# A change to a kernel

A Trainium2 kernel in raw Bass. Each change is traced through the code before it is run; then its result is given, and at the end why.

## The inputs

From the reference program:

~~~python
D_MODEL = 1024
BATCH = 1
SEQ = 512
DEPTH = 2
CONF_WIDTH = 512
CONF_KERNEL = 31
SC_WIDTH = 512
SC_KERNEL = 3
MLA_HEADS = 8
QK_NOPE = 64
QK_ROPE = 32
V_HEAD = 64
Q_LORA = 384
KV_LORA = 256
MLA_WIDTH = MLA_HEADS * V_HEAD
ROPE_THETA = 10000.0
Q_BLOCK = 128
N_BRANCH = 3
LN_EPS = 1e-5
RMS_EPS = 1e-6
DEEPNORM_ALPHA = (2 * DEPTH) ** 0.25
DEEPNORM_BETA = (8 * DEPTH) ** -0.25
ADA_SCALE = 0.5
IN_SIZES = (2 * CONF_WIDTH, CONF_WIDTH, 3 * SC_WIDTH, SC_WIDTH, Q_LORA, KV_LORA, QK_ROPE, MLA_WIDTH, N_BRANCH * D_MODEL)
D_IN = 2 * CONF_WIDTH + CONF_WIDTH + 3 * SC_WIDTH + SC_WIDTH + Q_LORA + KV_LORA + QK_ROPE + MLA_WIDTH + N_BRANCH * D_MODEL
CTX_LEN = 256
GRID_W = 64
N_MIXERS = 2
EXPAND = 2
D_INNER = EXPAND * D_MODEL
MLSTM_HEADS = 4
MLSTM_HEAD_DIM = D_INNER // MLSTM_HEADS
CHUNK = 64
CONV_K = 3
FOURIER_GROUPS = 8
FOURIER_GROUP_DIM = D_INNER // FOURIER_GROUPS
N_MLSTM_LAYERS = (DEPTH + 1) // 2
N_FOURIER_LAYERS = DEPTH // 2
EPS = 1e-6
H = MLSTM_HEADS
def setup_inputs(seed=0):
    out = dict(first_inputs(seed))
    for name, value in second_inputs(seed + 1).items():
        if name != "x":
            out[name + "_2"] = value
    return out
def setup_inputs(seed=0):
    import zlib
    import numpy as np
    out = dict(_drawn_inputs(seed))
    spreads = {}
    factors = {'b_ada': 8.0,
     'conv_a_w': 2.808,
     'conv_a_b': 8.0,
     'ln_a_g': 8.0,
     'ln_a_b': 8.0,
     'q_norm_g': 8.0,
     'kv_norm_g': 8.0,
     'w_uq': 8.0,
     'w_ukv': 4.372,
     'w_c_out': 4.558,
     'm_conv_b_2': 3.446,
     'm_b_i_2': 8.0}
    for name, (base, spread) in spreads.items():
        noise = np.random.default_rng([zlib.crc32(name.encode()), seed]).standard_normal(out[name].shape)
        drawn = base * np.exp(spread * noise) if base else spread * noise
        out[name] = __import__('jax').numpy.asarray(drawn.astype(out[name].dtype))
    for name, factor in factors.items():
        out[name] = (out[name] * factor).astype(out[name].dtype)
    return out
~~~

## The kernel

This version passes the check below. Parts that the changes do not touch are left out, as marked.

~~~python
from contextlib import ExitStack
import numpy as np
import concourse.bass as bass
from concourse import mybir
F32 = mybir.dt.float32
F32R = mybir.dt.float32r
I32 = mybir.dt.int32
ACT = mybir.ActivationFunctionType
ALU = mybir.AluOpType
AX = mybir.AxisListType.X
D = 1024
KT = D // 128
S = 512
# ... lines 14 to 22 left out
SM_SCALE = (NOPE + ROPE) ** -0.5
# ... lines 24 to 31 left out
FG = 8
FD = E2 // FG
# ... lines 34 to 37 left out
RING = 3
Q_BANK = (4, 5, 0, 1)
KV_BANK = (3, 6)
U_TMP = (0, 1, 3)
ADA_PARTS = 3 * D // S
# ... lines 43 to 51 left out
FIRST_VEC = _at = 3 * KT
# ... lines 53 to 65 left out
NVEC = _at
# ... lines 67 to 80 left out
def program(nc, io, known):
    ctx = ExitStack()
    with ctx:
# ... lines 84 to 91 left out
        R_H, R_U, R_W = 0, 16 * KB, 48 * KB
        R_ADA, R_L, R_B = 84 * KB, 92 * KB, 122 * KB
        R_T, R_Q, R_V, R_C = 138 * KB, 148 * KB, 180 * KB, 196 * KB
        T = 2 * KB
        x = at(R_H, [128, KT, S])
        uH, uL = at(R_U, [128, KT, S], F32R), at(R_U + 16 * KB, [128, KT, S], F32R)
        w_raw = [at(R_W + 4 * KB * i, [128, BLK]) for i in range(RING)]
        w_hi = [at(R_W + 4 * KB * (RING + i), [128, BLK], F32R) for i in range(RING)]
        w_lo = [at(R_W + 4 * KB * (2 * RING + i), [128, BLK], F32R) for i in range(RING)]
        ADA_RING = 8
        ada_raw = [at(o, [128, S]) for o in (R_ADA, R_ADA + T, R_T + 3 * T, R_T + 4 * T, *(R_Q + (6 + i) * T for i in range(2)),
                                             *(R_Q + (14 + i) * T for i in range(2)))]
        W_ADA = 256
        SHIFT, SCALE = 0, 1
# ... lines 106 to 112 stand in the diff
        def raw_of(b): return own_raw[b] if b in own_raw else w_raw[b % RING]
        def hi_of(b): return own_hi[b] if b in own_hi else w_hi[b % RING]
        def lo_of(b): return own_lo[b] if b in own_lo else w_lo[b % RING]
        q_lat, kv_lat = at(R_L, [128, 3, S]), at(R_L + 3 * T, [128, 2, S])
        qnH, qnL = at(R_L + 5 * T, [128, 3, S], F32R), at(R_L + 8 * T, [128, 3, S], F32R)
        knH, knL = at(R_L + 11 * T, [128, 2, S], F32R), at(R_L + 13 * T, [128, 2, S], F32R)
        PA = TAPS_A - 1
# ... lines 120 to 124 left out
        tmp = [at(R_T + T * i, [128, S]) for i in range(5)]
# ... lines 126 to 136 left out
        vec = at(R_C + 2 * T, [128, NVEC])
# ... lines 138 to 142 left out
        ada = at(o_small + 384, [128, 5, 3 * KT])
        o_small += 384 + 480 + 32
        eps_ln, eps_rms = at(o_small, [128, 1]), at(o_small + 32, [128, 1])
        scale1 = at(o_small + 64, [128, 2, KT])
# ... lines 147 to 156 left out
        banks = [ctx.enter_context(nc.psum_tensor(f"bank{i}", [128, 512], F32)) for i in range(8)]
        x_park = nc.dram_tensor("x_park", [KT, 128, S], F32, kind="Internal").ap()
        pe_done, act_done, dve_done = sem("pe_done"), sem("act_done"), sem("dve_done")
        weights_hi, weights_lo = sem("weights_hi"), sem("weights_lo")
        raw_landed = [sem(f"raw_landed{i}") for i in range(RING)]
        ada_landed = [sem(f"ada_landed{i}") for i in range(ADA_RING)]
        shift_landed, scale_landed = ([[sem(f"{n}_landed{g}{half}") for half in range(2)] for g in range(4)] for n in ("shift", "scale"))
        own_landed, first_vec_landed = sem("own_landed"), sem("first_vec_landed")
        ada_sums, ada_taken = sem("ada_sums"), sem("ada_taken")
        c_landed, vec_landed, consts_landed, pos_landed = (sem(f"{n}_landed") for n in ("c", "vec", "consts", "pos"))
        x_landed = [sem(f"x_landed{i}") for i in range(KT)]
# ... lines 168 to 260 left out
        P, A, Dn = cp.when, ca.when, cd.when
        def V(name, l=0, j=0, n=1):
            return vec[:, VEC[name, l] + j:VEC[name, l] + j + n]
# ... lines 264 to 289 left out
        ADA_DONE = [[max(m for m, t in enumerate(tiles) if t == k) for k in range(len(order))] for tiles, order in zip(ADA_TILE, ADA_ORDER)]
# ... lines 291 to 293 left out
        @block.sync
        def _(sp):
            def first_block(b):
                sp.dma_start(raw_of(b)[:], io["blocks"][b]).then_inc(own_landed if b in own_raw else raw_landed[b % RING], 16)
            def first_shift(g, half):
                tiles = io["w_ada"][8 * (g // 2) + 4 * half:8 * (g // 2) + 4 * half + 4].rearrange("t p c -> p t c")
# ... lines 300 to 316 stand in the diff
                sp.wait_ge(weights_lo, b + 1)
                sp.dma_start(w_raw[slot][:], io["blocks"][b + RING]).then_inc(raw_landed[slot], 16)
            def load_product(l, k):
                n = ADA_BEFORE[l] + k
                sp.dma_start(ada_raw[n % ADA_RING][:], io["w_ada"][ADA_ORDER[l][k]]).then_inc(ada_landed[n % ADA_RING], 16)
            def load_products(l, at):
                if at == ADA_FIRST:
                    sp.wait_ge(pe_done, P(l, "s", len(UNITS) - 1))
# ... lines 325 to 327 left out
                for k in range(len(ADA_ORDER[l]) - ADA_RING):
                    if at == ADA_AT[l][ADA_DONE[l][k]] + 1:
                        sp.wait_ge(ada_sums, len(ADA_PRODUCTS[0]) * l + ADA_DONE[l][k] + 1)
                        load_product(l, k + ADA_RING)
            for l in range(L1):
# ... lines 333 to 336 left out
                with sp.Fori(first // RING if l else 2, (first + ADA_FIRST) // RING) as i:
# ... lines 338 to 342 left out
            for n, source in enumerate(A_SOURCE):
                b = BASE_A - RING + n
                sp.wait_ge(weights_lo, b + 1)
                sp.dma_start(w_raw[b % RING][:], io["blocks"][source]).then_inc(raw_landed[b % RING], 16)
            with sp.Fori(BASE_B // RING - 1, NBLOCKS // RING - 1) as i:
# ... lines 348 to 350 left out
        def _(pool):
# ... lines 352 to 365 left out
            for b in range(B_UKV(0)):
                pool.wait_ge(weights_hi, b + 1)
                for i in range(0, BLK, POOL_PIECE):
                    part = slice(i, i + POOL_PIECE)
                    low = pool.tensor_tensor(lo_of(b)[:, part], raw_of(b)[:, part], hi_of(b)[:, part].bitcast(F32), ALU.subtract)
# ... lines 371 to 397 left out
        def _(act):
            split = [0]
            def split_to(n):
                while split[0] < min(n, NBLOCKS):
                    b = split[0]
                    if b in own_raw:
                        act.wait_ge(own_landed, 16)
                    elif b % RING == 0 and b:
                        act.wait_ge(raw_landed[0], 16 * (b // RING))
                    else:
                        act.wait_ge(raw_landed[b % RING], 16 * (b // RING + 1))
                    if b - RING == AB["gates", 0]:
                        act.wait_ge(dve_done, Dn("gate_w", 0))
                    elif b >= 2 * RING:
                        act.wait_ge(pe_done, P("block", b - (2 * RING if b < 3 * RING else RING)))
                    if b in UKV_BLOCKS:
                        act.activation(w_hi[b % RING][:].rearrange("p (t h c) -> p t h c", t=2, h=HEADS),
                                       by_head(w_raw[b % RING]).rearrange("p h t c -> p t h c"), ACT.Copy).then_inc(weights_hi, 1)
# ... lines 416 to 460 stand in the diff
                act.wait_ge(dve_done, Dn(l, "x_norm", j))
                act.activation(x[:, j, :], x[:, j, :], ACT.Identity, bias=V("ln_b", l, j)).then_inc(act_done, a(l, "y", j))
            def u_high(l, j):
                act.wait_ge(dve_done, Dn(l, "u", j))
                if j == 0:
                    act.wait_ge(pe_done, P("block", B_Y(l - 1) + 35))
                act.activation(uH[:, j, :], tmp[U_TMP[j % 3]][:], ACT.Identity, bias=scale1[:, 1, j:j + 1]).then_inc(act_done, a(l, "uH", j))
            def norm_squares(tiles, js, cols, label, tmp=tmp, ready=None):
                for j in js:
# ... lines 470 to 474 left out
                    act.activation(tmp[j % n][:, 0:cols], tiles[:, j, :], ACT.Square).then_inc(act_done, a(*label, "sq", j))
# ... lines 476 to 481 left out
            def norm_std(cols, n, label, tmp=tmp, bank=3):
# ... lines 483 to 485 left out
                act.activation(tmp[2][:, 0:cols], banks[bank][:, 0:cols], ACT.Sqrt, bias=eps_rms[:], scale=1.0 / (128 * n))\
                    .then_inc(act_done, a(*label, "std"))
            def norm_high(hi, j, cols, shift, label, tmp=tmp):
                act.wait_ge(dve_done, Dn(*label, "scaled", j))
                act.activation(hi[:, j, :], tmp[3 + j % 2][:, 0:cols], ACT.Identity, bias=shift).then_inc(act_done, a(*label, "uH", j))
            def x_source(l, i): return io["x"][i] if l == 0 else x_park[i]
            for l in range(L1):
# ... lines 493 to 498 left out
                def evac(dst, bank, label, step, func=ACT.Copy, **kw):
                    act.wait_ge(pe_done, P(*label))
                    act.activation(dst, bank, func, **kw).then_inc(act_done, a(*label))
                    if step is not None:
                        split_to(step + 1 + RING)
                def square(dst, src, label, j, free):
                    if free is not None:
                        act.wait_ge(pe_done, P(*free))
                    act.wait_ge(act_done, A(l, label, j))
                    act.activation(dst, src, ACT.Square).then_inc(act_done, a(l, label + "_sq", j))
                for j in range(3):
                    made_ahead = l and j == 1
                    evac(q_lat[:, j, :], banks[(0, 1, 4)[j]][:], (l, "q_lat", j), B_QL(l) + j if l and j != 1 else None)
                    if made_ahead:
                        for i in range(KT):
# ... lines 514 to 523 stand in the diff
                    act.wait_ge(dve_done, Dn("rope_angle"))
                    act.activation(rope[64:128, :], tmp[4][64:128, :], ACT.Sin).then_inc(act_done, a("rope_sin"))
                    root_ahead()
                    split_to(2 * RING + 1)
                act.wait_ge(pe_done, P(l, "q_sq", 2))
                act.activation(tmp[2][:, 0:128], banks[2][:, 0:128], ACT.Sqrt, bias=eps_rms[:], scale=1.0 / QL).then_inc(act_done, a(l, "q_std"))
                if l:
                    park_layer(l - 1)
                evac(kv_lat[:, 1, :], banks[6][:], (l, "kv_lat", 1), None)
                for j in range(2):
                    square(tmp[j % 2][:], kv_lat[:, j, :], "kv_lat", j, None)
                for j in range(3):
                    act.wait_ge(dve_done, Dn(l, "qn", j))
                    act.activation(qnH[:, j, :], q_lat[:, j, :], ACT.Copy).then_inc(act_done, a(l, "qnH", j))
                split_to(B_KVL(l) + 2 + RING)
                act.wait_ge(pe_done, P(l, "kv_sq", 1))
                act.activation(tmp[0][:], banks[2][:], ACT.Sqrt, bias=eps_rms[:], scale=1.0 / KVL).then_inc(act_done, a(l, "kv_std"))
                act.wait_ge(pe_done, P(l, "k_rope"))
                split_to(B_KR(l) + 1 + RING)
                for h in range(HEADS):
                    evac(qf[0:NOPE, h, :], banks[Q_BANK[h % 4]][0:NOPE, :], (l, "q", h), None)
                    if h in (2, 4):
                        split_to(B_UQ(l) + RING + h // 2)
# ... lines 547 to 550 left out
                for h in range(HEADS):
# ... lines 552 to 554 left out
                    if h == 3:
                        split_to(B_UQ(l) + RING + 3)
                for t in range(4):
                    evac(v_tok[:, t, :], banks[KV_BANK[t % 2]][:], (l, "v", t), None)
                split_to(B_UKV(l) + 2 + RING)
                unit, scored = [0], [0]
                def exp_unit():
# ... lines 562 to 570 left out
                    act.activation(prob[:, u % 2, 0:n], banks[3 + u % 2][:, 0:n], ACT.Exp, bias=nb[:, u % 2:u % 2 + 1],
                                   scale=SM_SCALE, accum_out=rs[:, u % 4:u % 4 + 1]).then_inc(act_done, a(l, "exp", u))
# ... lines 573 to 601 left out
                for j in range(NA):
                    def mid(j=j):
# ... lines 604 to 606 left out
                        act.activation(tmp[j % 2][:], banks[0][:], ACT.Tanh, scale=0.5).then_inc(act_done, a(l, "a2", j))
                        split_to(B_A(l) + 2 * j + 1 + RING)
                    units(2 * j, mid)
                    def mid(j=j):
                        act.wait_ge(pe_done, P(l, "a1", j))
                        split_to(B_A(l) + 2 * j + 2 + RING)
                    units(2 * j + 1, mid)
                for j in range(NA):
                    for k, name in enumerate(("xb", "gc", "gb", "bg")):
                        def mid(j=j, k=k, name=name):
# ... lines 617 to 621 left out
                            if name == "bg":
# ... lines 623 to 626 left out
                                act.activation(tmp[0][:], banks[k % 2][:], ACT.Tanh, scale=0.5).then_inc(act_done, a(l, "bg", j))
                            split_to(B_B(l) + 4 * j + k + 1 + RING)
# ... lines 629 to 631 left out
                for j in range(NA):
                    def mid(j=j):
# ... lines 634 to 638 left out
                        act.activation(tmp[0][:], banks[j % 2][:], ACT.Tanh, scale=0.5).then_inc(act_done, a(l, "ag", j))
                        split_to(B_AG(l) + j + 1 + RING)
                    units(24 + j, mid)
                for j in range(NA):
# ... lines 643 to 647 left out
                    act.activation(tmp[0][:], banks[j % 2][:], ACT.Tanh, scale=0.5).then_inc(act_done, a(l, "cg", j))
                    split_to(B_CG(l) + j + 1 + RING)
# ... lines 650 to 654 left out
                    act.activation(cH[:, j, :], tmp[1][:], ACT.Copy, scale=0.5).then_inc(act_done, a(l, "cH", j))
                def merge_gate(j, k):
# ... lines 657 to 662 left out
                    act.activation(sig[3 * c + k][:], banks[(3 * c + k) % 2][:], ACT.Tanh, scale=0.5)\
                        .then_inc(act_done, a(l, "mg", j, k))
                    split_to(B_Y(l) + 9 * q + 3 * c + k + 1 + RING)
# ... lines 666 to 674 left out
                act.activation(tmp[2][:, 0:128], banks[3][:, 0:128], ACT.Sqrt, bias=eps_ln[:], scale=1.0 / WA).then_inc(act_done, a(l, "a_std"))
                merge_gate(0, 0)
                merge_gate(0, 1)
                for j in range(NA):
# ... lines 679 to 681 left out
                    act.activation(a_acc[:, j, :], a_acc[:, j, :], ACT.Identity, bias=V("ln_a_b", l, j), scale=V("ln_a_g", l, j))\
                        .then_inc(act_done, a(l, "a_affine", j))
                    act.wait_ge(act_done, A(l, "a_affine", j))
                    act.activation(tmp[j % 2][:], a_acc[:, j, :], ACT.Tanh, scale=0.5).then_inc(act_done, a(l, "a_tanh", j))
                merge_gate(0, 2)
                for j in range(NA):
                    act.wait_ge(dve_done, Dn(l, "a_out", j))
                    act.activation(aH[:, j, :], a_acc[:, j, :], ACT.Copy, scale=0.25).then_inc(act_done, a(l, "aH", j))
# ... lines 690 to 695 left out
                for q in range(4):
                    if l == L1 - 1 and q == 1:
                        act.wait_ge(dve_done, Dn(l, "aL", NA - 1))
                        for i in range(KT):
                            act.dma_start(ctx_x[:, i, :], io["ctx"][i]).then_inc(ctx_landed, 16)
# ... lines 701 to 704 left out
                    for c in range(2):
                        for k in range(3):
                            act.wait_ge(pe_done, P(l, "yb", 2 * q + c, k))
                            split_to(B_Y(l) + 9 * q + 6 + (3 * c + k + 1) // 2 + RING)
                        j = 2 * q + c
                        act.wait_ge(dve_done, Dn(l, "m", j))
                        act.activation(mH[:, j, :], sig[3 * c][:], ACT.Copy, scale=0.5).then_inc(act_done, a(l, "mH", j))
                for j in range(KT):
                    act.wait_ge(pe_done, P(l, "wo", j))
                    split_to(B_O(l) + j + 1 + RING)
# ... lines 715 to 728 left out
                    if j in (5, 6):
                        for i in CONTEXT_PART[j]:
                            norm_high(cH2, i, CTX, ada[:, 3, i:i + 1], ("nc",), ctx_tmp)
# ... lines 732 to 738 left out
                if l == L1 - 1:
                    for i in CONTEXT_PART[7]:
                        norm_high(cH2, i, CTX, ada[:, 3, i:i + 1], ("nc",), ctx_tmp)
                act.wait_ge(pe_done, P(l, "x_sq", KT - 1))
                act.activation(tmp[2][:, 0:128], banks[3][:, 0:128], ACT.Sqrt, bias=eps_x[:], scale=1.0 / D).then_inc(act_done, a(l, "x_std"))
            split_to(AB["gates", 0] + 1 + RING)
            for j in range(KT):
# ... lines 746 to 748 left out
                act.activation(sq_t[j % 3][:], x[:, j, :], ACT.Square, bias=V("ln_b", L1 - 1, j)).then_inc(act_done, a("n0", "sq", j))
# ... lines 750 to 752 left out
            for j in range(KT):
                norm_high(uH, j, S, ada[:, 2, j:j + 1], ("n0",))
                if j + KT // 2 < KT:
                    layer_out(L1 - 1, j + KT // 2)
            def xm_out(h, c, middle=None):
# ... lines 758 to 771 left out
                split_to(AB["x", h, c] + 1 + RING)
# ... lines 773 to 839 left out
            for h in range(MH):
# ... lines 841 to 855 left out
                for e in range(NC):
# ... lines 857 to 863 left out
                    if e % 2:
                        split_to(AB["q", h, e // 2] + 1 + RING)
# ... lines 866 to 870 left out
                else:
# ... lines 872 to 875 left out
                    act.dma_start(mask_b[:], io["anticausal"]).then_inc(mask_landed, 16)
                for e in range(NC):
                    act.wait_ge(pe_done, P("k", h, e))
                    latents, context = KEY_BANK[e % 2]
                    act.activation(kH[:, e, CTX:], banks[latents][:], ACT.Copy, scale=DH ** -0.5).then_inc(act_done, a("kH", h, e))
                    act.activation(kH[:, e, 0:CTX], banks[context][:, 0:CTX], ACT.Copy, scale=DH ** -0.5).then_inc(act_done, a("kcH", h, e))
                    if e % 2:
                        split_to(AB["k", h, e // 2] + 1 + RING)
# ... lines 884 to 888 left out
                if more:
# ... lines 890 to 910 left out
                    if h == 0:
                        split_to(AB["gates", 1] + 1 + RING)
# ... lines 913 to 915 left out
                for i in range(4):
                    score_out(h, i)
                    if i == 0:
# ... lines 919 to 921 left out
                        act.activation(g_e[0:8, :], g_e[0:8, :], ACT.Ln, bias=ones[0:8, 0:1]).then_inc(act_done, a("g_ln"))
# ... lines 923 to 925 left out
            act.activation(m_cols[:, :, 2:4, :], m_cols[:, :, 2:4, :], ACT.Exp, scale=-1.0).then_inc(act_done, a("guard"))
# ... lines 927 to 931 left out
            for h in range(MH):
# ... lines 933 to 938 left out
                def weights_dir(i):
# ... lines 940 to 942 left out
                    for k in range(2):
                        bias = m_cols[:, i, k, 4 * k + h:4 * k + h + 1]
                        act.activation(w_dir[:, k, d0:d1], w_dir[:, k, d0:d1], ACT.Exp, bias=bias).then_inc(act_done, a())
                        spans = [(0, d0)] if k == 0 else [(0, CTX), (d1, SEQ)]
                        for lo, hi in spans:
                            if lo < hi:
                                act.activation(w_dir[:, k, lo:hi], g_row[:, k, lo:hi], ACT.Exp, bias=bias).then_inc(act_done, a())
                    ca.also("w_dir", h, i)
                def values(tiles):
                    for t in tiles:
# ... lines 953 to 956 left out
                def o_tanh(i):
                    act.wait_ge(pe_done, P("o", h, i))
                    act.wait_ge(dve_done, Dn("ya", *divmod(NC * h + i - 1, NC)) if h or i else Dn("m_cols"))
                    act.activation(t2[0][:], banks[0][:], ACT.Tanh, scale=0.5).then_inc(act_done, a("o", h, i))
                    split_to(B_Z(h) + 2 * i + 1 + RING)
                def z_tanh(i):
                    act.wait_ge(pe_done, P("z", h, i))
                    act.activation(t2[1][:], banks[1][:], ACT.Tanh, scale=0.5).then_inc(act_done, a("z", h, i))
                    split_to(B_Z(h) + 2 * i + 2 + RING)
# ... lines 966 to 971 left out
                def y_high(c):
# ... lines 973 to 975 left out
                    act.activation(yH[:, c, :], t2[2 + c % 2][:], ACT.Copy, scale=0.25).then_inc(act_done, a("yH", h, c))
# ... lines 977 to 993 left out
                act.activation(h_sd[:], h_mv[:, :, 1], ACT.Sqrt, bias=eps_rms[:]).then_inc(act_done, a("h_std", h))
# ... lines 995 to 1004 left out
                else:
                    act.wait_ge(pe_done, P("h_t", h, NC - 1))
                    act.dma_start(d_raw[:], io["dft"]).then_inc(dft_landed, 16)
                if h == MH - 1:
                    root_ahead()
                for j in range(KT):
# ... lines 1011 to 1015 left out
                    if j % 2:
                        split_to(B_W(h) + j // 2 + 1 + RING)
# ... lines 1018 to 1021 left out
            for j in range(KT):
                norm_high(uH, j, S, ada[:, 4, j:j + 1], ("n1",))
            def fu_evac(g):
                for c in range(2):
# ... lines 1026 to 1029 left out
                    split_to(B_FU(g) + c + 1 + RING)
# ... lines 1031 to 1036 left out
            def fz_evac(g):
# ... lines 1038 to 1040 left out
                act.activation(f_b[:], banks[5][:, 0:HP], ACT.Copy, scale=V("not_first")).then_inc(act_done, a("f_b", g))
                for c in range(2):
# ... lines 1043 to 1045 left out
                    act.activation(f_s[c][:], banks[c][:], ACT.Tanh, scale=0.5).then_inc(act_done, a("fz", g, c))
                    split_to(B_FZ(g) + c + 1 + RING)
            def fy_high(g):
                for c in range(2):
                    act.wait_ge(dve_done, Dn("fy", g, c))
                    act.activation(fyH[:, 2 * g + c, :], f_s[c][:], ACT.Copy, scale=0.5).then_inc(act_done, a("fyH", g, c))
# ... lines 1052 to 1061 left out
            for j in range(KT):
                act.wait_ge(pe_done, P("f_out", j))
                split_to(B_FO + 2 * j + 2 + RING)
                summed_square(("nf",), f_s, j, Dn("x3", j))
            norm_std(S, KT, ("nf",), (f_s[0], f_s[1], f_rstd))
            for j in range(KT):
                act.wait_ge(dve_done, Dn("out", j))
                act.dma_start(io["out"][j], x[:, j, :]).then_inc(out_stored, 16)
            act.wait_ge(out_stored, 16 * KT)
        @block.vector
        def _(dve):
            def wd(*label):
                dve.wait_ge(dve_done, Dn(*label) if label else cd.n)
            def wa(*label):
                dve.wait_ge(act_done, A(*label))
# ... lines 1077 to 1082 left out
            def low_of(scale, dst, src, hi, *label):
                dve.scalar_tensor_tensor(dst, src, scale, hi.bitcast(F32), ALU.mult, ALU.subtract).then_inc(dve_done, d(*label))
# ... lines 1085 to 1092 left out
            def first_sums(g, kind, tiles):
                acc, first = first_acc[g][kind], 0 if kind == SHIFT else BY_PE[g].stop
                for k in tiles:
                    if kind == SCALE and k in BY_PE[g]:
                        continue
                    if k % 4 == 0 or k == first:
                        dve.wait_ge((shift_landed, scale_landed)[kind][g][k // 4], 16)
                    src, c = ada_first[g][kind][k // 4][:, k % 4, :], c_act[:, k, 0:1]
                    if k == first:
                        dve.tensor_scalar(acc[:], src, c, None, ALU.mult).then_inc(dve_done, d())
                    else:
                        wd()
                        dve.scalar_tensor_tensor(acc[:], src, c, acc[:], ALU.mult, ALU.add).then_inc(dve_done, d())
# ... lines 1106 to 1112 left out
            def ada_folded(row, bias, first, n, slot):
                for m in range(4):
                    part, at = slice(32 * m, 32 * (m + 1)), 16 * slot
                    dve.tensor_tensor(ada[part, row, first:first + n], banks[7][part, at + m:at + 4 * n:4],
                                      V("b_ada", bias, first, n)[part, :], ALU.add).then_inc(dve_done, d())
# ... lines 1118 to 1152 left out
            def rope_angle():
                dve.wait_ge(pos_landed, 16)
                ang, turn = tmp[4][64:128, :], tmp[2][64:128, :]
                dve.tensor_copy(ang, tmp[2][64:128, :].bitcast(I32)).then_inc(dve_done, d())
# ... lines 1157 to 1167 left out
                wd()
                dve.tensor_scalar(ang, ang, r_quarter, None, ALU.add).then_inc(dve_done, d())
                wd()
                dve.tensor_scalar(ang, ang, 3.1415925, -3.1415925, ALU.min, ALU.max).then_inc(dve_done, d("rope_angle"))
            def first_out(g):
                wp("first_columns", g)
                dve.tensor_tensor(ada[:, 0, 2 * g:2 * g + 2], banks[7][:, 2 * g:2 * g + 2], V("b_ada", 0, 2 * g, 2), ALU.add).then_inc(dve_done, d())
# ... lines 1175 to 1191 stand in the diff
            first_low(KT - 2)
            first_low(KT - 1)
            def add_square(label, ring, total, j):
                n = len(ring)
                wa(*label, "sq", j)
                wd()
                dve.tensor_tensor(total[:], ring[0][:] if j == 1 else total[:], ring[j % n][:], ALU.add).then_inc(dve_done, d(*label, "added", j))
            def norm_scales(row, g):
                wd()
                dve.tensor_scalar(scale1[:, 0, :], ada[:, row, KT:2 * KT], 1.0, None, ALU.add).then_inc(dve_done, d())
                wd()
                dve.tensor_tensor(scale1[:, 1, :], scale1[:, 0, :], V("norm_g", 0, KT * g, KT), ALU.mult).then_inc(dve_done, d())
# ... lines 1204 to 1211 left out
            def norm_parts(tiles, hi, lo, js, cols, shift, label, tmp=tmp, ready=None, rstd=None):
                def low_part(j):
                    wa(*label, "uH", j)
                    dve.scalar_tensor_tensor(lo[:, j, :], tmp[3 + j % 2][:, 0:cols], shift(j), hi[:, j, :].bitcast(F32),
                                             ALU.add, ALU.subtract).then_inc(dve_done, d(*label, "uL", j))
                for j in js:
                    if j >= 2:
                        wd(*label, "uL", j - 2)
                    if ready:
                        wa(*ready(j))
                    dve.scalar_tensor_tensor(tmp[3 + j % 2][:, 0:cols], tiles[:, j, :], scale1[:, 1, j:j + 1],
# ... lines 1223 to 1228 left out
            def context_parts(js):
                norm_parts(ctx_x, cH2, cL2, js, CTX, lambda i: ada[:, 3, i:i + 1], ("nc",), ctx_tmp)
            def gate_over_alpha(l):
                gate = ada[:, l, 2 * KT:3 * KT]
                wd()
                dve.tensor_scalar(gate, gate, 1.0 / ALPHA, None, ALU.mult).then_inc(dve_done, d())
            def input_scales(l):
                wd()
                dve.tensor_scalar(scale1[:, 1, :], ada[:, l, KT:2 * KT], 1.0, None, ALU.add).then_inc(dve_done, d())
                wd()
                dve.tensor_tensor(scale1[:, 0, :], scale1[:, 1, :], V("ln_g", l - 1, 0, KT), ALU.mult).then_inc(dve_done, d())
                wd()
                dve.tensor_tensor(scale1[:, 1, :], scale1[:, 1, :], V("ln_b", l - 1, 0, KT), ALU.mult).then_inc(dve_done, d())
                wd()
                dve.tensor_tensor(scale1[:, 1, :], scale1[:, 1, :], ada[:, l, 0:KT], ALU.add).then_inc(dve_done, d(l, "input_scales"))
# ... lines 1244 to 1260 left out
            for l in range(L1):
                if l == 0:
                    wd()
                    dve.wait_ge(vec_landed, 16)
# ... lines 1265 to 1270 left out
                for j in range(KT + 1 if l else 0):
                    if j < KT:
                        if j >= 3:
                            wd(l, "uL", j - 3)
                        dve.scalar_tensor_tensor(tmp[U_TMP[j % 3]][:], x[:, j, :], scale1[:, 0, j:j + 1], banks[6][:], ALU.mult, ALU.mult)\
                            .then_inc(dve_done, d(l, "u", j))
                    if j:
                        wa(l, "uH", j - 1)
                        dve.scalar_tensor_tensor(uL[:, j - 1, :], tmp[U_TMP[(j - 1) % 3]][:], scale1[:, 1, j - 1:j], uH[:, j - 1, :].bitcast(F32),
                                                 ALU.add, ALU.subtract).then_inc(dve_done, d(l, "uL", j - 1))
# ... lines 1281 to 1287 left out
                for j in range(3):
                    dve.scalar_tensor_tensor(q_lat[:, j, :], q_lat[:, j, :], V("q_norm_g", l, j), banks[2][:],
                                             ALU.mult, ALU.mult).then_inc(dve_done, d(l, "qn", j))
                for j in range(3):
                    wa(l, "qnH", j)
                    low(qnL[:, j, :], q_lat[:, j, :], qnH[:, j, :], l, "qnL", j)
                products(B_KR(l))
                def turned_keys(bank):
# ... lines 1296 to 1299 left out
                    for half in (slice(64, 96), slice(96, 128)):
                        dve.tensor_tensor(tmp[2][half, :], tmp[3][64:96, :], tmp[4][64:96, :], ALU.add).then_inc(dve_done, d())
# ... lines 1302 to 1495 left out
                for j in range(KT):
# ... lines 1497 to 1500 left out
                    dve.scalar_tensor_tensor(x[:, j, :], banks[j % 2][:], ada[:, l, 2 * KT + j:2 * KT + j + 1], held[:, j, :], ALU.mult, ALU.add)\
# ... lines 1502 to 1527 left out
            norm_parts(x, uH, uL, range(KT), S, lambda j: ada[:, 2, j:j + 1], ("n0",), ready=lambda j: (L1 - 1, "y", j), rstd=banks[5])
# ... lines 1529 to 1531 left out
            def conv(h, c, first=0, last=12):
                w = lambda k: V("m_conv_w", 0, 9 * (NC * h + c) + k)
                bias = V("m_conv_b", 0, NC * h + c)
# ... lines 1535 to 1545 left out
                order = line_steps[:1] + steps[:3] + line_steps[1:2] + steps[3:6] + line_steps[2:] + steps[6:]
                if n == 3:
                    order = line_steps + steps
                for out, src, k in order[first:last]:
                    if out is line and k == 3 or out is grid and k == 0:
                        dve.tensor_scalar(out, src, w(k), bias, ALU.mult, ALU.add).then_inc(dve_done, d())
# ... lines 1552 to 1554 left out
                if last == len(order):
# ... lines 1556 to 1716 left out
            for h in range(MH):
                def values(tiles):
                    for t in tiles:
# ... lines 1720 to 1789 left out
                for j in range(KT):
# ... lines 1791 to 1793 left out
                    dve.scalar_tensor_tensor(x[:, j, :], banks[W_BANK[j % 4]][:], ada[:, 2, 2 * KT + j:2 * KT + j + 1], x[:, j, :],
# ... lines 1795 to 1800 left out
            norm_parts(x, uH, uL, range(KT), S, lambda j: ada[:, 4, j:j + 1], ("n1",), rstd=banks[3])
# ... lines 1802 to 1843 left out
            for j in range(KT):
# ... lines 1845 to 1847 left out
                dve.scalar_tensor_tensor(x[:, j, :], banks[OUT_BANK[j % 2]][:], ada[:, 4, 2 * KT + j:2 * KT + j + 1], x[:, j, :],
# ... lines 1849 to 1854 left out
        def _(pe):
# ... lines 1856 to 1862 left out
            def chunk(out, tiles, label, ends=(), middle=None):
                for n, (b, s, xh, xl) in enumerate(tiles):
                    if n == len(tiles) // 2 and middle:
                        middle()
                    if n == 0 or b != tiles[n - 1][0]:
                        pe.wait_ge(weights_lo, b + 1)
                    wh, wl = w_at(b, s)
                    mm = product(out, wh, wl, xh, xl, n == 0, n == len(tiles) - 1)
                    if b in ends and n + 1 < len(tiles) and tiles[n + 1][0] != b:
                        mm.then_inc(pe_done, p("block", b))
                mm.then_inc(pe_done, p(*label))
                if tiles[-1][0] in ends:
                    cp.also("block", tiles[-1][0])
# ... lines 1876 to 1878 left out
            def u_chunk(bank, b, label, middle=None):
                chunk(bank[:], [(b, k, uH[:, k, :], uL[:, k, :]) for k in range(KT)], label, (b,), middle)
            def first_chunks(out, b, labels, ready, xh=uH, xl=uL):
                for k in range(KT):
                    pe.wait_ge(dve_done, ready(k))
                    for n, bank in enumerate(out):
                        if k == 0:
                            pe.wait_ge(weights_lo, b + n + 1)
                        wh, wl = w_at(b + n, k)
                        mm = product(bank[:], wh, wl, xh[:, k, :], xl[:, k, :], k == 0, k == KT - 1)
                        if k == KT - 1:
# ... lines 1890 to 1897 stand in the diff
                        first_columns(step)
                        continue
                    k, n = step
                    pe.wait_ge(dve_done, Dn(0, "uL", k))
                    if k == 0:
                        pe.wait_ge(weights_lo, n + 1)
                    mm = product(banks[n][:], *w_at(n, k), uH[:, k, :], uL[:, k, :], k == 0, k == KT - 1)
# ... lines 1905 to 1913 left out
            def sum_quarters(bank, tile, first, last, label):
                for j in range(4):
                    mm = pe.matmul(bank[32 * j:32 * j + 32, 0:128], ones[:, 0:32], tile[:, 128 * j:128 * (j + 1)], start=first, stop=last)
                mm.then_inc(pe_done, p(*label))
# ... lines 1918 to 1924 left out
            def keep_busy(bank, n):
                for _ in range(n):
                    pe.matmul(banks[bank][:], ones[:], vec[:, 0:512], start=True, stop=True)
            def context_tile(c, middle=None):
                b = AB["x", 0, c]
                pe.wait_ge(dve_done, Dn("nc", "uL", KT - 1))
# ... lines 1931 to 1935 left out
            def norm_sums(js, cols, label, tmp=tmp, bank=3):
                for j in js:
                    pe.wait_ge(act_done, A(*label, "sq", j))
                    if tmp is sq_t:
                        sum_quarters(banks[bank], sq_t[j % 3], j == 0, j == KT - 1, (*label, "sq", j))
# ... lines 1941 to 1944 left out
            def sums_of_two(label, total, square):
                pe.wait_ge(dve_done, Dn(*label, "added", KT - 2))
                sum_quarters(banks[3], total, True, False, (*label, "sq_first"))
                pe.wait_ge(act_done, A(*label, "sq", KT - 1))
                sum_quarters(banks[3], square, False, True, (*label, "sq", KT - 1))
            def first_columns(g):
                for i in range(2):
                    part, o = slice(128 * i, 128 * (i + 1)), KT + 2 * g + i
                    for k in BY_PE[g]:
                        if i == 0 and k % 4 == 0:
                            pe.wait_ge(scale_landed[g][k // 4], 16)
                        pe.matmul(banks[7][:, o:o + 1], ada_first[g][SCALE][k // 4][:, k % 4, part], c_act[:, k, 0:1],
                                  start=(k == 0), stop=(k == KT - 1))
                    if BY_PE[g].stop < KT:
                        if i == 0:
                            pe.wait_ge(dve_done, Dn("first_acc", g))
                        pe.matmul(banks[7][:, o:o + 1], first_acc[g][SCALE][:, part], ones[:, 0:1], start=False, stop=True)
                pe.wait_ge(dve_done, Dn("first_acc", g))
                for i in range(2):
                    o = 2 * g + i
                    mm = pe.matmul(banks[7][:, o:o + 1], first_acc[g][SHIFT][:, 128 * i:128 * (i + 1)], ones[:, 0:1], start=True, stop=True)
                mm.then_inc(pe_done, p("first_columns", g))
            pe.wait_ge(dve_done, Dn("c_act"))
            for l in range(L1):
# ... lines 1969 to 1973 left out
                if l:
                    first_chunks(banks[0:2], B_QL(l), [(l, "q_lat", j) for j in range(2)], lambda k: Dn(l, "uL", k))
                    u_chunk(banks[4], B_QL(l) + 2, (l, "q_lat", 2))
                    u_chunk(banks[3], B_KVL(l), (l, "kv_lat", 0))
                else:
                    first_four([banks[0], banks[1], banks[4], banks[3]], [*((l, "q_lat", j) for j in range(3)), (l, "kv_lat", 0)])
# ... lines 1980 to 1986 stand in the diff
                pe.wait_ge(act_done, A(l, "q_std"))
                for j in range(2):
                    pe.wait_ge(act_done, A(l, "kv_lat_sq", j))
                    if j == 0:
                        pe.wait_ge(dve_done, Dn(l, "qn", 2))
                    sum_rows(banks[2], tmp[j % 2][:], 2, j, (l, "kv_sq", j))
# ... lines 1993 to 1998 left out
                for h in range(1, HEADS):
# ... lines 2000 to 2002 left out
                    tiles = [(B_UQ(l) + (3 * h + k) // 8, (3 * h + k) % 8, qnH[:, k, :], qnL[:, k, :]) for k in range(3)]
                    ends = [B_UQ(l) + i for i in range(3) if 3 * h <= 8 * i + 7 < 3 * h + 3]
                    chunk(banks[Q_BANK[h % 4]][:], tiles, (l, "q", h), ends)
# ... lines 2006 to 2135 left out
                for j in range(NA):
# ... lines 2137 to 2139 left out
                    sum_quarters(banks[3], tmp[j % 2], j == 0, j == NA - 1, (l, "a_sq", j))
                merge(0, 1, lambda: spread(banks[3], tmp[2], (l, "a")))
                for q in range(4):
# ... lines 2143 to 2146 left out
                    for c in range(2):
                        jj = 2 * q + c
                        for k in range(3):
# ... lines 2150 to 2158 left out
                            b, half = B_Y(l) + 9 * q + 6 + (3 * c + k) // 2, (3 * c + k) % 2
                            xh, xl = ((aH, aL), (bH, bL), (cH, cL))[k]
                            chunk(banks[2 + n % 5][:], [(b, 4 * half + i, xh[:, i, :], xl[:, i, :]) for i in range(NA)],
                                  (l, "yb", jj, k), (b,) if half else ())
# ... lines 2163 to 2173 left out
                for j in range(KT):
                    pe.wait_ge(act_done, A(l, "x_sq", j))
                    sum_quarters(banks[3], sq_t[j % 3], j == 0, j == KT - 1, (l, "x_sq", j))
# ... lines 2177 to 2200 left out
            def xm(h, c):
# ... lines 2202 to 2213 left out
                pair(AB["x", h, c], range(KT), lambda k: (uH[:, k, :], uL[:, k, :]), lambda k: (cH2[:, k, :], cL2[:, k, :]),
# ... lines 2215 to 2238 left out
            for k in range(KT):
                pe.wait_ge(dve_done, Dn("n0", "uL", k))
                for c in range(2):
                    mm = product(banks[c][:], *w_at(AB["x", 0, c], k), uH[:, k, :], uL[:, k, :], k == 0, k == KT - 1)
# ... lines 2243 to 2332 left out
            for h in range(MH):
                def values(tiles):
                    for t in tiles:
# ... lines 2336 to 2447 left out
            first_chunks(banks[0:2], B_FU(0), [("fu", 0, c) for c in range(2)], lambda k: Dn("n1", "uL", k))
# ... lines 2449 to 2484 left out
def block_of(tiles):
    b = np.zeros((128, BLK), np.float32)
    for i, t in enumerate(tiles):
# ... lines 2488 to 2552 left out
def second_blocks(g):
# ... lines 2554 to 2561 left out
    def square(m):
        t = tiles_of(m).reshape(-1, 128, 128)
        return [block_of(t[8 * i:8 * i + 8]) for i in range(2)]
# ... lines 2565 to 2567 left out
    for h in range(MH):
        more = h + 1 < MH
        out += [x_block(h + 1, 0)] if more else []
        out += square(g["m_w_q_2"][0, h]) + square(g["m_w_k_2"][0, h])
# ... lines 2572 to 2578 left out
    order = np.concatenate([np.r_[0:128, 128, 255:128:-1] + FD * q for q in range(FG)])
    w = g["f_w_in_2"][0]
    u, z = tiles_of(w[:, :E2]), tiles_of(w[:, E2:][:, order])
# ... lines 2582 to 2586 left out
    for t in tiles_of(g["f_w_out_2"][0][order]):
# ... lines 2588 to 2605 left out
def layout(inputs):
    g = {k: np.asarray(v) for k, v in inputs.items()}
    vectors = vectors_of(g)
    blocks = [b for l in range(L1) for b in layer_blocks(g, l)]
    blocks += second_blocks(g)
    ada = [w.reshape(KT, 128, ADA_PARTS, S).transpose(2, 0, 1, 3) for w in (*g["w_ada"], *g["w_ada_2"])]
    ada = np.concatenate([a.reshape(-1, 128, S) for a in (ada[0], np.stack([ada[1], ada[3]], axis=1), ada[2])])
# ... lines 2613 to 2625 left out
def kernel(**inputs):
# ... lines 2627 to 2629 left out
    def build(known):
        nc = bacc.Bacc("TRN2", target_bir_lowering=False, num_devices=1)
        io = {n: nc.dram_tensor(n, a.shape, mybir.dt.from_np(a.dtype), kind="ExternalInput").ap() for n, a in arrays.items()}
        io["out"] = nc.dram_tensor("out", (KT, 128, S), F32, kind="ExternalOutput").ap()
# ... lines 2634 to 2638 left out
~~~

## The check

Each version is built for the chip and then run in the instruction-level simulator with its race detector on. The run must end, and the outputs must be finite and agree with the reference within bounds. A version can fail by a data race, a semaphore race, a deadlock, NaN or inf, wrong values, a read of memory that it has not written, or a refusal by the build. The simulator fills memory that was never written with NaN and refuses most reads of bytes that still belong to an earlier tile.

## Change 1, to the kernel above

~~~diff
--- before.py
+++ after.py
@@ -106,7 +106,7 @@
         ada_first = [[[at(o * KB, [128, KT // 2, W_ADA]) for o in pair] for pair in (places[0:2], places[2:4])]
                      for places in ((122, 126, 130, 134), (180, 184, 188, 192), (92, 96, 100, 104), (108, 112, 116, 148))]
         first_acc = [[at(R_ADA + KB * (2 * g + kind), [128, W_ADA]) for kind in range(2)] for g in range(4)]
-        BY_PE = (range(KT), range(2), range(2), range(KT // 2))
+        BY_PE = (range(KT), range(4), range(4), range(6))
         own_raw = {3: at(152 * KB, [128, BLK])}
         own_hi = {b: at((8 * b + 132) * KB, [128, BLK], F32R) for b in range(RING, 2 * RING)}
         own_lo = {b: at((8 * b + 136) * KB, [128, BLK], F32R) for b in range(RING, 2 * RING)}
@@ -300,17 +300,28 @@
                 sp.dma_start(ada_first[g][SHIFT][half][:], tiles[:, :, W_ADA * (g % 2):W_ADA * (g % 2 + 1)]).then_inc(shift_landed[g][half], 16)
             def first_x(j):
                 sp.dma_start(x[:, j, :], io["x"][j]).then_inc(x_landed[j], 16)
+            def first_scale(g, half):
+                tiles = io["w_ada"][16 + 8 * (g // 2) + 4 * half:16 + 8 * (g // 2) + 4 * half + 4].rearrange("t p c -> p t c")
+                sp.dma_start(ada_first[g][SCALE][half][:], tiles[:, :, W_ADA * (g % 2):W_ADA * (g % 2 + 1)]).then_inc(scale_landed[g][half], 16)
             sp.dma_start(c_in[:], io["c_cols"]).then_inc(c_landed, 16)
             first_block(0)
             for g in range(4):
-                first_shift(g, 0)
-                first_shift(g, 1)
+                if g == 0:
+                    first_shift(g, 0)
+                    first_shift(g, 1)
+                else:
+                    for half in range(2):
+                        first_shift(g, half)
+                        first_scale(g, half)
                 first_x(2 * g)
-                if g == 0:
-                    first_block(2)
+                first_x(2 * g + 1)
+                if g < 2:
+                    first_block(2 + g)
             for b in range(RING + 1, 2 * RING):
                 sp.wait_ge(weights_lo, b - RING + 1)
                 first_block(b)
+            sp.dma_start(tmp[2][:].bitcast(I32), io["positions"].partition_broadcast(128)).then_inc(pos_landed, 16)
+            sp.dma_start(vec[:, FIRST_VEC:], io["vectors"][:, FIRST_VEC:]).then_inc(vec_landed, 16)
             sp.dma_start(ident[:], io["ident"]).then_inc(consts_landed, 16)
             sp.dma_start(mask[:], io["causal"]).then_inc(consts_landed, 16)
             def load_block(b, slot):
@@ -416,45 +427,32 @@
                     else:
                         act.activation(hi_of(b)[:], raw_of(b)[:], ACT.Copy).then_inc(weights_hi, 1)
                     split[0] += 1
-            def first_scale(g, half):
-                tiles = io["w_ada"][16 + 8 * (g // 2) + 4 * half:16 + 8 * (g // 2) + 4 * half + 4].rearrange("t p c -> p t c")
-                act.dma_start(ada_first[g][SCALE][half][:], tiles[:, :, W_ADA * (g % 2):W_ADA * (g % 2 + 1)]).then_inc(scale_landed[g][half], 16)
-            def first_x(j):
-                act.dma_start(x[:, j, :], io["x"][j]).then_inc(x_landed[j], 16)
-            def first_block(b):
-                act.dma_start(raw_of(b)[:], io["blocks"][b]).then_inc(own_landed if b in own_raw else raw_landed[b % RING], 16)
+            def first_scale(half):
+                tiles = io["w_ada"][16 + 4 * half:16 + 4 * half + 4].rearrange("t p c -> p t c")
+                act.dma_start(ada_first[0][SCALE][half][:], tiles[:, :, 0:W_ADA]).then_inc(scale_landed[0][half], 16)
             def first_u(j):
                 if j % 2 == 0:
                     act.wait_ge(dve_done, Dn("first_out", j // 2))
                 act.wait_ge(x_landed[j], 16)
                 act.activation(uH[:, j, :], x[:, j, :], ACT.Identity, bias=ada[:, 0, j:j + 1], scale=scale1[:, 0, j:j + 1])\
                     .then_inc(act_done, a(0, "uH", j))
-                if j >= 3:
-                    act.wait_ge(dve_done, Dn(0, "uL", j - 3))
-                act.activation(tmp[U_TMP[j % 3]][:], x[:, j, :], ACT.Identity, bias=ada[:, 0, j:j + 1], scale=scale1[:, 0, j:j + 1])\
-                    .then_inc(act_done, a(0, "u", j))
+                if j < KT - 2:
+                    if j >= 3:
+                        act.wait_ge(dve_done, Dn(0, "uL", j - 3))
+                    act.activation(tmp[U_TMP[j % 3]][:], x[:, j, :], ACT.Identity, bias=ada[:, 0, j:j + 1], scale=scale1[:, 0, j:j + 1])\
+                        .then_inc(act_done, a(0, "u", j))
             act.dma_start(vec[:, 0:FIRST_VEC], io["vectors"][:, 0:FIRST_VEC]).then_inc(first_vec_landed, 16)
-            first_block(1)
-            first_scale(0, 0)
-            first_scale(0, 1)
-            first_x(1)
+            act.dma_start(raw_of(1)[:], io["blocks"][1]).then_inc(raw_landed[1], 16)
+            first_scale(0)
+            first_scale(1)
             act.wait_ge(c_landed, 16)
             act.activation(c_t[:], c_in[:], ACT.Tanh, scale=0.5).then_inc(act_done, a("c_tanh"))
-            first_block(3)
-            for g in (1, 2):
-                first_scale(g, 0)
-                first_scale(g, 1)
-                first_x(2 * g + 1)
             split_to(2)
-            first_scale(3, 1)
-            first_scale(3, 0)
-            first_x(KT - 1)
-            act.dma_start(tmp[2][:].bitcast(I32), io["positions"].partition_broadcast(128)).then_inc(pos_landed, 16)
-            act.dma_start(vec[:, FIRST_VEC:], io["vectors"][:, FIRST_VEC:]).then_inc(vec_landed, 16)
             for j in range(KT):
-                if j == 2:
-                    split_to(RING + 1)
+                if j in (2, 4):
+                    split_to(RING + j // 2 - 1)
                 first_u(j)
+            split_to(2 * RING)
             def root_ahead():
                 act.activation(spare[:], eps_rms[:], ACT.Sqrt).then_inc(act_done, a())
             def layer_out(l, j):
@@ -514,10 +512,9 @@
                             layer_out(l - 1, i)
                         split_to(B_QL(l) + j + 1 + RING)
                 if l == 0:
-                    split_to(2 * RING)
                     evac(kv_lat[:, 0, :], banks[3][:], (l, "kv_lat", 0), None)
                 for j in range(3):
-                    square(tmp[j % 2][:], q_lat[:, j, :], "q_lat", j, (l, "q_sq", j - 2) if j >= 2 else None)
+                    square(tmp[U_TMP[j]][:], q_lat[:, j, :], "q_lat", j, None)
                 if l:
                     evac(kv_lat[:, 0, :], banks[3][:], (l, "kv_lat", 0), B_KVL(l))
                 else:
@@ -1175,17 +1172,24 @@
                 dve.tensor_tensor(scale1[:, 0, 2 * g:2 * g + 2], banks[7][:, KT + 2 * g:KT + 2 * g + 2], scale1[:, 1, 2 * g:2 * g + 2], ALU.add)\
                     .then_inc(dve_done, d("first_out", g))
             def first_low(j):
-                wa(0, "u", j)
+                if j < KT - 2:
+                    wa(0, "u", j)
+                else:
+                    wd()
+                    dve.tensor_scalar(tmp[U_TMP[j % 3]][:], x[:, j, :], scale1[:, 0, j:j + 1], ada[:, 0, j:j + 1], ALU.mult, ALU.add)\
+                        .then_inc(dve_done, d())
+                    wd()
+                    wa(0, "uH", j)
                 low(uL[:, j, :], tmp[U_TMP[j % 3]][:], uH[:, j, :], 0, "uL", j)
             dve.wait_ge(first_vec_landed, 16)
             dve.tensor_scalar(scale1[:, 1, :], V("b_ada", 0, KT, KT), 1.0, None, ALU.add).then_inc(dve_done, d())
             wd()
             for g in range(4):
                 if g:
-                    first_sums(g, SHIFT, range(0, 3 if g > 1 else 0))
+                    first_sums(g, SHIFT, range(KT // 2))
                     first_low(2 * g - 2)
                     first_low(2 * g - 1)
-                first_sums(g, SHIFT, range(3 if g > 1 else 0, KT))
+                first_sums(g, SHIFT, range(KT // 2 if g else 0, KT))
                 first_sums(g, SCALE, range(KT))
                 cd.also("first_acc", g)
                 first_out(g)
@@ -1890,8 +1894,8 @@
                             mm.then_inc(pe_done, p(*labels[n]))
                             cp.also("block", b + n)
             def first_four(banks, labels):
-                order = [0, (0, 0), (1, 0), (0, 1), (1, 1), 1, (0, 2), (1, 2), (2, 0), (3, 0), (2, 1), (3, 1), 2, (2, 2), (3, 2),
-                         *((k, 3) for k in range(4)), (4, 0), (5, 0), (4, 1), 3, (5, 1), (4, 2), (5, 2), (4, 3), (5, 3),
+                order = [0, (0, 0), (1, 0), (0, 1), (1, 1), (0, 2), (1, 2), 1, (2, 0), (3, 0), (2, 1), (3, 1), (2, 2), (3, 2), 2,
+                         *((k, 3) for k in range(4)), *((4, n) for n in range(4)), (5, 0), (5, 1), 3, (5, 2), (5, 3),
                          *((k, n) for k in (6, 7) for n in range(4))]
                 for step in order:
                     if step in range(4):
@@ -1980,7 +1984,7 @@
                     u_chunk(banks[6], B_KVL(l) + 1, (l, "kv_lat", 1))
                 for j in range(3):
                     pe.wait_ge(act_done, A(l, "q_lat_sq", j))
-                    sum_quarters(banks[2], tmp[j % 2], j == 0, j == 2, (l, "q_sq", j))
+                    sum_quarters(banks[2], tmp[U_TMP[j]], j == 0, j == 2, (l, "q_sq", j))
                 if l:
                     u_chunk(banks[6], B_KVL(l) + 1, (l, "kv_lat", 1), turn)
                 u_chunk(banks[7], B_KR(l), (l, "k_rope"), None if l else turn)
~~~

### Trace

1. Hunks in order.
- `BY_PE`: scale tiles summed by PE become 8, 4, 4, 6 for g = 0..3.
- SP: all `first_x` and blocks 0, 2, 3 go on SP, as do scale loads for g = 1..3, positions (`tmp[2]`) and the vec tail. Semaphores: `x_landed`, `scale_landed`, `raw_landed`, `own_landed`, `pos_landed`, `vec_landed`.
- ACT: keeps vec head, block 1 and the two scale halves of g = 0. `first_u` writes `tmp` only for j < 6. Splits move: to 3 at j = 2, to 4 at j = 4, to 6 after the loop.
- ACT squares of `q_lat` go to `tmp[0]`, `tmp[1]`, `tmp[3]` with no free wait.
- DVE `first_low` for j = 6, 7 computes its own u into `tmp[0]`, `tmp[1]`. Shift sums before `first_low` are now tiles 0..3.
- PE: `first_four` order, and `sum_quarters` reads `tmp[U_TMP[j]]`.

2. `BY_PE` by hand. At g = 1, PE takes k = 0..3 and waits `scale_landed[1][0]`. DVE has first = 4 and waits `scale_landed[1][1]` at k = 4, with `k == first` initialising the accumulator. At g = 3, PE takes k = 0..5 and waits halves 0 and 1 at k = 0 and 4. DVE has first = 6, and `k % 4 == 0 or k == first` makes it wait half 1. Accumulation starts at k = 0, and `first_acc` closes it with stop=True. At g = 0, stop is 8, so PE never reads the unwritten scale accumulator. The sums are complete.

3. Addresses. Scale g3 half 1 is 148–152 KB, `own_raw[3]` is 152–156, and own_hi/own_lo for 3, 4, 5 run 156–180. g1 takes 180–196, `tmp` 138–148 and x 0–16. None of the early loads overlap.

4. Does each load increment what its reader expects? Block 0 gives `raw_landed[0]` 16, block 1 (ACT) gives `raw_landed[1]` 16, and block 2 gives `raw_landed[2]` 16. Block 3 goes to `own_landed` through `b in own_raw`. Block 4 brings `raw_landed[1]` to 32 after `weights_lo >= 2`, and block 5 brings `raw_landed[2]` to 32 after `weights_lo >= 3`. Splits of 4 and 5 wait 16*(1+1) = 32. The counts agree.

5. Can PE's new order deadlock? Step (0, 2) waits `weights_lo` 3 before `first_columns(1)`. Block 2's split precedes `first_u(2)` on ACT and follows `first_u(0)` and `first_u(1)`, which need `first_out(0)` and the loads of x 0 and 1. Its raw load has no wait on SP, so this resolves. Step (0, 3) waits `weights_lo` 4. Block 3 splits before `first_u(4)`, after `first_u(3)`, which needs `first_out(1)` and uL 0. Those come from `first_columns(1)` and `first_low(0)`, both earlier. Steps (4, n) need uL 4, which follows `first_out(2)`, whose columns(2) step is already past. Steps (5, 0) and (5, 1) need uL 5, computed in DVE's g = 3 pass before `first_out(3)`; columns(3) comes next. No cycle is found.

6. Bank 7: PE writes columns(g+1) while DVE may read columns g? Columns(1) follows PE's wait on uL 1, which DVE makes after `first_out(0)`. Columns(2) follows uL 3, after `first_out(1)`. Columns(3) follows uL 5, after `first_out(2)`. PE and DVE do not meet in bank 7.

7. `first_low` at j = 6. Its operation is now
`dve.tensor_scalar(tmp[U_TMP[j % 3]][:], x[:, j, :], scale1[:, 0, j:j + 1], ada[:, 0, j:j + 1], ALU.mult, ALU.add)`.
Operands are legal: SBUF input and two fp32 pointer scalars of one dtype. `scale1` and `ada` column 6 come from `first_out(3)`, covered by `wd()`. `tmp[0]` was last read by `first_low(3)`, also covered by `wd()`. ACT's write of it for j = 3 was waited for through `wa(0, "u", 3)`.

8. Who orders `x[:, 6, :]` for this read? It is written by SP's `sp.dma_start(x[:, j, :], io["x"][j]).then_inc(x_landed[j], 16)`. The printed wait is ACT's `act.wait_ge(x_landed[j], 16)` inside `first_u(6)`. DVE learns of ACT's progress through `wa(0, "uH", j)`, but this stands after the tensor_scalar. Before it stands only `wd()`, which is DVE's own semaphore. The latest ACT event DVE has waited for is u 5, and that covers `x_landed` only up to 5.

9. Is there an indirect order? DVE has waited `shift_landed[3]`, `scale_landed[3]` and PE's `first_columns(3)`. PE's waits up to that step are `c_act`, uL up to 5, `weights_lo` up to 4, scale halves and `first_acc`. None follows the landing of x 6. SP issues shift and scale of g = 3 before `first_x(6)`, so their completion says nothing about x 6, which is behind them. The Trainium skill's DMA page says that two DMAs through the same engine are not ordered and that the completion semaphore is what shows landed data. The old code waited for `wa(0, "u", j)`, and ACT had taken `x_landed[j]`; that path went with the replaced operation.

10. For j = 7 the same: `first_low(6)` ended with a wait on uH 6, giving `x_landed[6]`, while `x[:, 7, :]` has its own semaphore. ACT may not yet have reached `first_u(7)` when DVE reads tile 7. Both reads are unordered. The helpers `wp` and `low` and the lines after `first_sums` are partly left out; the printed bodies of `first_low` and `first_out` carry no x wait.

11. Squares: `tmp[0]`, `tmp[1]`, `tmp[3]` differ, so dropping the wait for q_sq 0 costs nothing among them. Overwriting them after the u pass follows PE's q_lat completion, which needs uL 7. The kv squares into `tmp[0]` and `tmp[1]` follow ACT's wait on q_sq 2. PE reads the matching `U_TMP[j]`. Later writers of `tmp[3]` are partly in left-out lines.

12. Positions land in `tmp[2]`, which `U_TMP` = (0, 1, 3) avoids, and `rope_angle` waits `pos_landed`. The vec tail has its wait too.

13. Weighing: counts, banks and the order of steps hold. The fault is DVE's read of `x[:, 6, :]` and `x[:, 7, :]`, with no wait ordering it after the loads. Timing may let the data land first, giving right values, but nothing orders the accesses, so the race detector should report it. The forecast is a data race between SP's x load and DVE's tensor_scalar.

Verdict before the run: it fails with a data race (chance of passing: 7 in 100).

### Result

The version failed with a data race.

~~~text
RaceCondition: Single-core race (core 0)
READ(t1_0_49) without proper synchronization with prior op WRITE(t1_0_49) that updates x_landed6 to 16, but this READ only waited on x_landed6 >= 0. The prior op is SDMA packets on HWDGE queue of SP (qSPDynamicHW) engines 0,1,2,3,4,5,6,7,8,9,10,11,12,13,14,15 (#24 on engine 0).
Prior Instruction I-268 :  SP DMACopy out=[dt.float32@t1_0_49_set+3072:[[4096, 128], [1, 512]]] in=[dt.float32@x_set+393216:[[512, 128], [1, 512]]] queue=qSPDynamicHW mode=Copy oob_is_err=True cce_op=AluOpType.bypass single_packet=False ant_dge_precooked=True  update:S[x_landed6]+=16
Current Instruction I-5035 : DVE TensorScalarPtr wait:S[dve_done]>=63 out=[dt.float32@t71_141312_119_set:[[512, 128], [1, 512]]] in=[dt.float32@t1_0_49_set+3072:[[4096, 128], [1, 512]], dt.float32@t100_208448_148_set+6:[[16, 128], [1, 1]], dt.float32@t97_207872_145_set+6:[[120, 128], [1, 1]]] op0=AluOpType.mult reverse0=False op1=AluOpType.add reverse1=False apply_transpose=False is_tensor_scalar_addr=False is_scalar_tensor_tensor=False is_tensor_tensor_scan=False negate_second_output=False  update:S[dve_done]++1
~~~

## Trying a fix

Steps 8 to 10 found this. DVE I-5035 is `first_low(6)`'s `dve.tensor_scalar`, which waits only for `dve_done` 63; SP's I-268 writes tile 6 and raises `x_landed6` to 16. DVE must wait for `x_landed[j]` itself, before the read, for j = 7 as well.

~~~diff
--- before.py
+++ after.py
@@ -1177,4 +1177,5 @@
                 else:
                     wd()
+                    dve.wait_ge(x_landed[j], 16)
                     dve.tensor_scalar(tmp[U_TMP[j % 3]][:], x[:, j, :], scale1[:, 0, j:j + 1], ada[:, 0, j:j + 1], ALU.mult, ALU.add)\
                         .then_inc(dve_done, d())
~~~

The wait orders both new reads after the full count of their own loads. Each `x_landed[j]` is raised once, and SP issues those loads before its first `weights_lo` wait, so no cycle arises. Counts and space stay the same. A fault hidden behind the first remains possible, chiefly the `q_lat` square now put in `tmp[3]`, whose other users lie partly in left-out lines, but a pass is likely. Chance of passing: 86 in 100.

The patched version passed the check.

The run confirms that the added wait cures the race on tile 6, and the whole check passes; the patched version was not run on a chip. The wait sits before both new reads, tile 7 included, though no run tested tile 7's wait alone. It adds only the order that the reads need and gives up no part of the change. The forecast's worry about `tmp[3]` rested on left-out lines, and the run reported nothing there. No printed line shows another place to mend.

## Why change 1 failed

The rule comes from the Trainium skill's DMA page: only the full increment of 16 means that all data landed, and the writes of two DMAs through the same engine are not ordered. Before the change, `wa(0, "u", j)` stood first and DVE read only `tmp` and `uH`, so it had no read of `x` here. After it DVE reads `x[:, 6, :]` behind `wd()` alone, so a chip could compute uL 6 from stale bytes when the load is late; no run measured how often.

The trace in hindsight. The forecast was right. Steps 8 and 9 decided it: the only printed wait on `x_landed` was ACT's, and no path through PE or through the shift and scale semaphores of g = 3 reached DVE. Step 10's second case, tile 7, is not shown by the message; the patched version guards it with the same line. The pass agrees with steps 2 to 6 on counts, bank 7 and PE order. Steps 10 and 11 named left-out lines, and the patched version touches none of them.

To carry over. When a change makes an engine read a DMA-loaded tile directly instead of another engine's result made from it, check that the new reader waits, before that read, on the load's full count or on an event that is itself ordered after another engine's wait for that count.
